# A change to a kernel

A Trainium2 kernel in Tile. Each change is traced through the code before it is run; then its result is given, and at the end why.

## The inputs

From the reference program:

~~~python
D_MODEL = 1024
BATCH = 1
SEQ = 1024
DEPTH = 1
MIX_WIDTH = D_MODEL
POOL_WIDTH = MIX_WIDTH // 2
POOL_WINDOWS = (2, 4, 8, 16)
N_POOL_GROUPS = len(POOL_WINDOWS)
POOL_GROUP_DIM = POOL_WIDTH // N_POOL_GROUPS
ATTN_WIDTH = MIX_WIDTH - POOL_WIDTH
HEAD_DIM = 64
N_ATTN_HEADS = ATTN_WIDTH // HEAD_DIM
DILATED_BRANCHES = ((128, 1), (512, 4), (2048, 16))
ATTN_BLOCK = 128
IN_WIDTH = POOL_WIDTH + 3 * ATTN_WIDTH
N_REL_BUCKETS = 32
REL_MAX_EXACT = N_REL_BUCKETS // 2
REL_MAX_DISTANCE = 2048
N_EXPERTS = 32
TOP_K = 4
D_EXPERT = D_MODEL
SWIGLU_LIMIT = 7.0
SWIGLU_ALPHA = 1.702
MOE_BLOCK = 128
PLE_DIM = 256
NORM_EPS = 1e-6
NEG_INF = -1e30
kernel_name = "hybrid_pool_dilated_attn_moe_ple"
_drawn_inputs = setup_inputs
def setup_inputs(seed: int = 0) -> dict:
    key = jax.random.key(seed)
    ks = jax.random.split(key, 24)
    f32 = jnp.float32
    nrm = lambda k, shape, s: jax.random.normal(k, shape, f32) * s
    gain = lambda k, shape: 1.0 + 0.05 * jax.random.normal(k, shape, f32)
    return {
        "x": nrm(ks[0], (BATCH, SEQ, D_MODEL), 1.0),
        "p": nrm(ks[1], (DEPTH, BATCH, SEQ, PLE_DIM), 1.0),
        "g_mix": gain(ks[2], (DEPTH, D_MODEL)),
        "w_in": nrm(ks[3], (DEPTH, D_MODEL, IN_WIDTH), D_MODEL ** -0.5),
        "w_pool": nrm(ks[4], (DEPTH, N_POOL_GROUPS, POOL_GROUP_DIM, POOL_GROUP_DIM), POOL_GROUP_DIM ** -0.5),
        "pool_scale": gain(ks[5], (DEPTH, POOL_WIDTH)),
        "rel_bias": nrm(ks[6], (N_REL_BUCKETS, N_ATTN_HEADS), 0.5),
        "w_out": nrm(ks[7], (DEPTH, MIX_WIDTH, D_MODEL), MIX_WIDTH ** -0.5),
        "g_ffn": gain(ks[8], (DEPTH, D_MODEL)),
        "w_router": nrm(ks[9], (DEPTH, D_MODEL, N_EXPERTS), D_MODEL ** -0.5),
        "b_router": nrm(ks[10], (DEPTH, N_EXPERTS), 0.01),
        "w_gate_up": nrm(ks[11], (DEPTH, N_EXPERTS, D_MODEL, 2 * D_EXPERT), D_MODEL ** -0.5),
        "b_gate_up": nrm(ks[12], (DEPTH, N_EXPERTS, 2 * D_EXPERT), 0.01),
        "w_down": nrm(ks[13], (DEPTH, N_EXPERTS, D_EXPERT, D_MODEL), D_EXPERT ** -0.5),
        "b_down": nrm(ks[14], (DEPTH, N_EXPERTS, D_MODEL), 0.01),
        "g_ple": gain(ks[15], (DEPTH, D_MODEL)),
        "w_ple_gate": nrm(ks[16], (DEPTH, D_MODEL, D_MODEL), D_MODEL ** -0.5),
        "w_ple_proj": nrm(ks[17], (DEPTH, PLE_DIM, D_MODEL), PLE_DIM ** -0.5),
        "g_final": gain(ks[18], (D_MODEL,)),
    }
def setup_inputs(seed=0):
    import zlib
    import numpy as np
    out = dict(_drawn_inputs(seed))
    spreads = {}
    factors = {'b_gate_up': 8.0, 'b_down': 8.0, 'g_ple': 7.58}
    for name, (base, spread) in spreads.items():
        noise = np.random.default_rng([zlib.crc32(name.encode()), seed]).standard_normal(out[name].shape)
        drawn = base * np.exp(spread * noise) if base else spread * noise
        out[name] = __import__('jax').numpy.asarray(drawn.astype(out[name].dtype))
    for name, factor in factors.items():
        out[name] = (out[name] * factor).astype(out[name].dtype)
    return out
~~~

## The kernel

This version passes the check below. Parts that the changes do not touch are left out, as marked.

~~~python
import math
from contextlib import ExitStack
import numpy as np
import concourse.bass as bass
import concourse.tile as tile
from concourse import mybir
from concourse.bass import ds
from concourse._compat import with_exitstack
F32 = mybir.dt.float32
F32R = mybir.dt.float32r
BF = mybir.dt.bfloat16
I32 = mybir.dt.int32
U32 = mybir.dt.uint32
AF = mybir.ActivationFunctionType
OP = mybir.AluOpType
AX = mybir.AxisListType
PSUM = bass.MemoryType.PSUM
DRAM = bass.MemoryType.DRAM
D = 1024
T = 1024
NT = T // 128
NK = D // 128
NH = 8
NE = 32
# ... lines 25 to 37 stand in the diff
MAXROWS = 128 + 32 * max(REM)
def distance_tables():
    y = np.arange(RLEN)
    dist = 1023 - y
    n = np.maximum(dist, 1).astype(np.float32)
    large = 16 + (np.log(n / np.float32(16)) / np.float32(math.log(2048 / 16)) * np.float32(16)).astype(np.int32)
    bucket = np.where(dist < 16, dist, np.minimum(large, NBUCKET - 1))
    mult = np.zeros(RLEN, np.int32)
    for window, dil in ((128, 1), (512, 4), (2048, 16)):
        mult += (dist >= 0) & (dist <= window) & (dist % dil == 0)
    onehot = np.zeros((NBUCKET, RLEN), np.float32)
    ok = mult > 0
    onehot[bucket[ok], y[ok]] = -1.0
    add = np.full((1, RLEN), BIG, np.float32)
    add[0, ok] = -np.log(mult[ok].astype(np.float64)).astype(np.float32)
    return onehot, add
def row_bc(ap_1d, n, parts=128):
    return bass.AP(tensor=ap_1d.tensor, offset=ap_1d.offset, ap=[[0, parts], [1, n]])
@with_exitstack
def layer(ctx, tc, x, p, g_mix, w_in, w_pool, pool_scale, rel_bias, w_out, g_ffn, w_router,
          b_router, w_gate_up, b_gate_up, w_down, b_down, g_ple, w_ple_gate, w_ple_proj, g_final,
          onehot, addm, out, dbg=None):
    nc = tc.nc
    pe, act, dve, pool, sp = nc.tensor, nc.scalar, nc.vector, nc.gpsimd, nc.sync
    x, p, out = x[0], p[0, 0], out[0]
    w_in, w_out, w_router = w_in[0], w_out[0], w_router[0]
    w_gate_up, b_gate_up, w_down, b_down = w_gate_up[0], b_gate_up[0], w_down[0], b_down[0]
    w_ple_gate, w_ple_proj = w_ple_gate[0], w_ple_proj[0]
    consts = ctx.enter_context(tc.tile_pool(name="consts", bufs=1, side="left"))
    dr = ctx.enter_context(tc.tile_pool(name="dr", bufs=1, space=DRAM))
    ctx.enter_context(tc.manual_schedule())
    io = consts.tile([128, 128], I32, name="io")
# ... lines 70 to 75 stand in the diff
        pe.matmul(ps, wl, xh, start=False, stop=stop)
    def split(hi, lo, src):
        act.activation(hi, src, AF.Copy)
        dve.tensor_tensor(lo, src, hi.bitcast(F32), OP.subtract)
    def rstd_of(pl, ss):
        v = pl.tile([128, 1], F32, name="rv", bufs=3)
        dve.tensor_scalar(v, ss, 1.0 / D, 1e-6, op0=OP.mult, op1=OP.add)
        s = pl.tile([128, 1], F32, name="rs", bufs=3)
# ... lines 84 to 87 left out
        dve.scalar_tensor_tensor(a, r, v, r, op0=OP.mult, op1=OP.mult)
        dve.tensor_scalar(a, a, -0.5, 1.5, op0=OP.mult, op1=OP.add)
# ... lines 90 to 115 left out
    raw, wh, wl = {}, {}, {}
    def load_w(key, src, shape):
        raw[key] = stg.tile([128, 1024], F32, name="wr", bufs=min(3, nstg))
        sp.dma_start(raw[key].rearrange("p (k c) -> p k c", k=shape[0]), src)
    def split_w(key, shape):
        h = stg.tile([128, 1024], F32R, name="wh", bufs=nstg)
        l = stg.tile([128, 1024], F32R, name="wl", bufs=nstg)
        split(h, l, raw.pop(key))
        wh[key] = h.rearrange("p (k c) -> p k c", k=shape[0])
        wl[key] = l.rearrange("p (k c) -> p k c", k=shape[0])
# ... lines 126 to 172 left out
    stg_p = tc.tile_pool(name="stg2", bufs=1, side="right", reuse_waits="tile")
# ... lines 174 to 181 left out
    pool.iota(cnt, pattern=[[1, 16]], base=1, channel_multiplier=0, allow_small_or_imprecise_dtypes=True)
# ... lines 183 to 209 left out
        for half in range(2):
# ... lines 211 to 219 left out
    def window(g):
        u = ut[g % 2]
        src, w = u, 1
        a = 0
        while w < 2 << g:
            dst = ut[2 + a % 2]
            lo = 2 * w - 1
            dve.tensor_tensor(dst[:, lo:], src[:, lo:], src[:, lo - w:16 + T - w], OP.add)
            src, w, a = dst, 2 * w, a + 1
# ... lines 229 to 235 left out
        for half in range(2):
# ... lines 237 to 240 left out
    order = [0, 1, 2, 3, 4, 8, 5, 9, 6, 10, 7, 11]
# ... lines 242 to 287 left out
    mixb_p = tc.tile_pool(name="mixb", bufs=1, side="left", reuse_waits="tile")
    mixb = mixb_p.__enter__()
    mixB = mixb.tile([128, 4, T], F32, name="mixB")
    at_p = tc.tile_pool(name="at", bufs=1, side="right", reuse_waits="tile")
    at = at_p.__enter__()
# ... lines 293 to 301 left out
    SE, LS, ET, ON = {}, {}, {}, {}
# ... lines 303 to 325 left out
    def t_unit(u):
# ... lines 327 to 330 left out
        for s in range(2):
            se = SE.pop((u, s))
            for j0 in range(0, i + 1, 4):
# ... lines 334 to 337 left out
                dst = ET[u // 2, s][:, j0:j1, (i % 2) * 128:(i % 2) * 128 + 128]
# ... lines 339 to 379 left out
        if u >= 8 and u < 32 and u % 4 == 2:
            split_wo((u - 8) // 4)
            load_wo((u - 8) // 4 + 2)
        if 1 <= u <= 32:
            t_unit(u - 1)
        if u >= 2 and u % 2 == 1 or u == 33:
            pv((u - 3) // 2)
    split_wo(6)
# ... lines 388 to 394 stand in the diff
    psC = psC_p.__enter__()
    acc = dr.tile([T + MAXROWS, D], F32, name="acc")
    h2d = dr.tile([T + MAXROWS, D], F32, name="h2d")
    gffn = f3.tile([128, D], F32, name="gffn")
    act.dma_start(gffn, row_bc(g_ffn, D))
    wrt = f3.tile([128, NK, NE], F32, name="wrt")
# ... lines 401 to 411 stand in the diff
        sp.dma_start(xr[i], x[i * 128:(i + 1) * 128, :])
        h = f3.tile([128, NK, 128], F32R, name="mh", bufs=2)
        l = f3.tile([128, NK, 128], F32R, name="ml", bufs=2)
        for n, m in ((0, mixA), (1, mixB)):
            split(h[:, 4 * n:4 * n + 4, :], l[:, 4 * n:4 * n + 4, :], m[:, :, i * 128:(i + 1) * 128])
        ms[i] = (h, l)
    def out_gemm(i):
        ps1[i] = psC.tile([128, 2, 512], F32, name="x1", bufs=2)
        h, l = ms.pop(i)
        for k in range(NK):
            t = wo[k // 2]
            for b in range(2):
                s = slice(512 * b, 512 * b + 512)
                mm3(ps1[i][:, b, :], h[:, k, :], l[:, k, :], t[:, 2 * (k % 2), s], t[:, 2 * (k % 2) + 1, s],
                    k == 0, k == NK - 1)
    def out_tail(i):
        r0 = slice(i * 128, (i + 1) * 128)
        x1 = f3.tile([128, D], F32, name="x1", bufs=2)
        dve.tensor_tensor(x1, ps1.pop(i).rearrange("p b c -> p (b c)"), xr.pop(i), OP.add)
        sp.dma_start(acc[r0, :], x1)
        y = f3.tile([128, D], F32, name="y2", bufs=2)
        ss = f3.tile([128, 1], F32, name="ss", bufs=2)
        act.activation(y, x1, AF.Square, accum_out=ss)
        r = rstd_of(f3, ss)
# ... lines 436 to 443 stand in the diff
    LG = None if dbg is None else f3.tile([128, NT, NE], F32, name="LG")
    def route(i):
        y = Y2.pop(i)
        yT = f3.tile([128, NK, 128], F32, name="yT", bufs=2)
        for b in range(2):
            t = psC.tile([128, 4, 128], F32, name="t", bufs=2)
            for k in range(4):
                pe.transpose(t[:, k, :], y[:, (4 * b + k) * 128:(4 * b + k + 1) * 128], ident)
            act.activation(yT[:, 4 * b:4 * b + 4, :], t, AF.Copy)
        lp = psC.tile([128, NE], F32, name="lp", bufs=1)
        for k in range(NK):
            pe.matmul(lp, yT[:, k, :], wrt[:, k, :], start=(k == 0), stop=(k == NK - 1))
        lg = f3.tile([128, NE], F32, name="lg", bufs=2)
        dve.tensor_tensor(lg, lp, brt, OP.add)
# ... lines 458 to 466 left out
        dve.tensor_tensor(EQ[:, i], iota32[:, None, :].to_broadcast([128, 4, NE]),
                          f8[:, :, None].to_broadcast([128, 4, NE]), OP.is_equal)
        with nc.allow_low_precision(reason="zeros and ones"):
            dve.tensor_reduce(msk[:, i, :], EQ[:, i].rearrange("p k e -> p e k"), axis=AX.X, op=OP.add)
    prep_tile(0)
    for i in range(NT):
        if i + 1 < NT:
            prep_tile(i + 1)
        out_gemm(i)
        if i:
            route(i - 1)
        out_tail(i)
# ... lines 479 to 506 stand in the diff
        pe.matmul(pp[:, i + 1:, :], ones, msk[:, i:i + 1, :].to_broadcast([128, NT - 1 - i, NE]),
                  start=False, stop=False)
    pe.matmul(pp, tri, msk, start=False, stop=True)
    pc = psC.tile([128, NE], F32, name="lp", bufs=1)
    for i in range(NT):
        pe.matmul(pc, ones, msk[:, i, :], start=(i == 0), stop=(i == NT - 1))
# ... lines 513 to 522 stand in the diff
    dve.scalar_tensor_tensor(kcol, pk, 32.0, rcol, op0=OP.mult, op1=OP.add)
    above = rt.tile([NE, NE], F32, name="above")
    dve.tensor_scalar(above, krow, kcol, None, op0=OP.is_gt)
    rank = rt.tile([NE, 1], F32, name="rank")
    dve.tensor_reduce(rank, above, axis=AX.X, op=OP.add)
    perm = rt.tile([NE, NE], F32, name="perm")
    dve.tensor_scalar(perm, rank_row, rank, None, op0=OP.is_equal)
    cntc = rt.tile([NE, 2], F32, name="cntc")
    dve.tensor_copy(cntc[:, 0:1], pcol[:NE])
# ... lines 532 to 535 left out
    order = rt.tile([1, NE], I32, name="order")
# ... lines 537 to 572 left out
    pv_ = psC.tile([128, NT, NE], F32, name="x1", bufs=2)
    pg_ = psC.tile([128, NT, NE], F32, name="x1", bufs=2)
# ... lines 575 to 582 left out
    with nc.allow_low_precision(reason="exact parts"):
        dve.tensor_copy(aux[:, :, :, 1], pcol[:, :, None].to_broadcast([128, NT, NE]))
        pool.memset(aux[:, :, :, 2], 1.0)
        g = f3.tile([128, NT, NE], F32, name="gp")
        dve.tensor_copy(g, pg_)
        for c in range(3, 6):
            dve.tensor_copy(aux[:, :, :, c], g)
            if c < 5:
                dve.tensor_tensor(g, g, aux[:, :, :, c], OP.subtract)
    if dbg is not None and "rt" in dbg:
        sp.dma_start(dbg["lg"].rearrange("(i p) e -> p i e", p=128), LG)
        sp.dma_start(dbg["rt"], place)
        sp.dma_start(dbg["order"], order)
        sp.dma_start(dbg["spill"], spill)
        sp.dma_start(dbg["h2"], h2d[:T])
# ... lines 598 to 654 stand in the diff
    for s in range(NE + 1):
        if s < NE:
            chunks += [("g", s, k) for k in range(NK)]
        if s:
            chunks += [("d", s - 1, k) for k in range(4)]
    expert = {}
    raws, parts = {}, {}
    def load_chunk(c):
        kind, s, k = chunks[c]
        if s not in expert:
            expert[s] = sp.value_load(order[0:1, s:s + 1], min_val=0, max_val=NE - 1)
        e = expert[s]
        raws[c] = wp.tile([128, 2048], F32, name="raw", bufs=5)
        if kind == "g":
            sp.dma_start(raws[c], w_gate_up[ds(e, 1), k * 128:(k + 1) * 128, :].rearrange("a p c -> p (a c)"))
# ... lines 670 to 680 stand in the diff
        oh = mo.tile([128, NT, 128 + 128 * max(REM)], BF, name="oh", bufs=1)
        for i in range(NT):
            dve.tensor_scalar(oh[:, i, :w], slots[:, :w], place[:, i, s:s + 1], None, op0=OP.is_equal)
        S[s]["oh"] = oh
        sel = mo.tile([64, 128], F32R, name="sel", bufs=4)
        dve.tensor_copy(sel, perm2[:, s:s + 1].to_broadcast([64, 128]))
        S[s]["sel"] = sel
        if REM[s]:
            sel4 = mo.tile([128, 128], F32R, name="sel4", bufs=4)
            dve.tensor_scalar(sel4, blk, perm4[:, s:s + 1], None, op0=OP.mult)
            S[s]["sel4"] = sel4
    def lists(s):
        oh = S[s].pop("oh")
        n = 1 + REM[s]
        ps = psM.tile([128, 8, 6], F32, name="m", bufs=1)
        for b in range(n):
            for i in range(NT):
                pe.matmul(ps[:, b, :], oh[:, i, 128 * b:128 * b + 128], aux[:, i, s, :],
                          start=(i == 0), stop=(i == NT - 1))
        for b in range(n):
            gate = mo.tile([128, 1], F32, name=f"gate{b}", bufs=4)
            dve.tensor_reduce(gate, ps[:, b, 3:6], axis=AX.X, op=OP.add)
            tok = mo.tile([128, 1], F32, name="tok", bufs=2)
            dve.tensor_reduce(tok, ps[:, b, 0:2], axis=AX.X, op=OP.add)
            no = mo.tile([128, 1], F32, name="no", bufs=2)
            dve.tensor_scalar(no, ps[:, b, 2:3], -1.0, 1.0, op0=OP.mult, op1=OP.add)
            idx = mo.tile([128, 1], I32, name=f"idx{b}", bufs=4)
            if b == 0:
                dve.scalar_tensor_tensor(idx, no, spare, tok, op0=OP.mult, op1=OP.add)
                xg = mo.tile([128, D], F32, name="xg", bufs=2)
                src = h2d
# ... lines 712 to 718 stand in the diff
            S[s][b] = (gate, idx, xg)
    def x_main(s, b):
        xg = S[s][0][2]
        if b == 0:
            S[s]["xh"] = mo.tile([128, NK, 128], F32R, name="xh", bufs=2)
            S[s]["xl"] = mo.tile([128, NK, 128], F32R, name="xl", bufs=2)
        t = psM.tile([128, 4, 128], F32, name="m", bufs=1)
        for k in range(4):
            pe.transpose(t[:, k, :], xg[:, (4 * b + k) * 128:(4 * b + k + 1) * 128], ident)
        split(S[s]["xh"][:, 4 * b:4 * b + 4, :], S[s]["xl"][:, 4 * b:4 * b + 4, :], t)
    def quarters(src, name):
# ... lines 730 to 736 stand in the diff
        for b in range(1, 1 + REM[s]):
            S[s]["xr", b] = quarters(S[s][b][2], "xr")
    def gu_bias(s):
        S[s]["gu"] = psM.tile([128, 4, 512], F32, name="gu", bufs=1)
# ... lines 741 to 750 stand in the diff
        for b in range(1, 1 + REM[s]):
            if k == 0:
                S[s]["gur", b] = psM.tile([128, 512], F32, name="r" if b == 1 else "d", bufs=1)
                for a in range(2):
                    pe.matmul(S[s]["gur", b], S[s]["sel4"], bgr[:, a], start=(a == 0), stop=False)
            for j in range(4):
                pe.matmul(S[s]["gur", b][32 * j:32 * j + 32, :], S[s]["xr", b][:, k, :], raw[:, :, j, :],
                          start=False, stop=(k == NK - 1))
    def swiglu(g, u, w):
        sg = mo.tile([128, 512], F32, name="sg", bufs=2)[:, :w]
        uc = mo.tile([128, w], F32, name=f"uc{w}", bufs=2)
        act.activation(sg, g, AF.Sigmoid, scale=1.702)
        act.activation(uc, u, AF.Identity, bias=1.0)
        dve.tensor_scalar(uc, uc, 8.0, -6.0, op0=OP.min, op1=OP.max)
        dve.scalar_tensor_tensor(uc, sg, c7, uc, op0=OP.min, op1=OP.mult)
        dve.scalar_tensor_tensor(uc, g, 7.0, uc, op0=OP.min, op1=OP.mult)
        return uc
    def act_main(s):
        gu = S[s]["gu"]
        S[s]["a"] = [swiglu(gu[:, f, :], gu[:, 2 + f, :], 512) for f in range(2)]
    def act_rem(s):
        for b in range(1, 1 + REM[s]):
            r = S[s]["gur", b]
            S[s]["ar", b] = swiglu(r[:, :256], r[:, 256:], 256)
    def a_main(s, f):
        if f == 0:
            S[s]["ah"] = mo.tile([128, NK, 128], F32R, name="ah", bufs=2)
            S[s]["al"] = mo.tile([128, NK, 128], F32R, name="al", bufs=2)
        t = psM.tile([128, 4, 128], F32, name="m", bufs=1)
        for k in range(4):
            pe.transpose(t[:, k, :], S[s]["a"][f][:, k * 128:(k + 1) * 128], ident)
        split(S[s]["ah"][:, 4 * f:4 * f + 4, :], S[s]["al"][:, 4 * f:4 * f + 4, :], t)
    def a_rem(s):
# ... lines 784 to 799 stand in the diff
        if REM[s] and kp == 0:
            S[s]["dr"] = psM.tile([128, 2, 256], F32, name="r", bufs=1)
            for a in range(2):
                pe.matmul(S[s]["dr"][:, :REM[s], :], S[s]["sel4"],
                          bdr[:, a:a + 1, :].to_broadcast([128, REM[s], 256]), start=(a == 0), stop=False)
        for b in range(1, 1 + REM[s]):
            for kk in range(2):
                k = 2 * kp + kk
                for j in range(4):
                    pe.matmul(S[s]["dr"][32 * j:32 * j + 32, b - 1, :], S[s]["atr", b][:, k, :],
                              raw[:, kk, 256 * j:256 * j + 256], start=False,
                              stop=(k == NK - 1 and b == REM[s]))
    def add_rows(dst, idx, src):
        pool.indirect_dma_start(out=dst, out_offset=bass.IndirectOffsetOnAxis(ap=idx[:, :1], axis=0),
                                in_=src, in_offset=None, compute_op=OP.add)
    def y_out(s):
        gate, idx, _ = S[s][0]
        y = mo.tile([128, D], F32, name="y", bufs=2)
        act.activation(y, S[s]["d"].rearrange("p b c -> p (b c)"), AF.Copy, scale=gate)
# ... lines 819 to 879 stand in the diff
            nb = nc.values_load(spill[0:1, ds(i, 1)], min_val=0, max_val=T // 128)
            with tc.For_i(0, nb, 1):
                e = sp.value_load(order[0:1, ds(i, 1)], min_val=0, max_val=NE - 1)
                col = mo.tile([128, NT], F32, name="col", bufs=1)
                dve.tensor_tensor(col[:, :, None], place[:, :, ds(i, 1)],
                                  base[:, None, ds(i, 1)].to_broadcast([128, NT, 1]), OP.subtract)
                dve.tensor_scalar(base[:, ds(i, 1)], base[:, ds(i, 1)], 128.0, None, op0=OP.add)
                ax = mo.tile([128, NT, 6], BF, name="ax", bufs=1)
                dve.tensor_copy(ax[:, :, None, :], aux[:, :, ds(i, 1), :])
                sel = mo.tile([64, 128], F32R, name="sel", bufs=4)
                dve.tensor_copy(sel, perm2[:, ds(i, 1)].to_broadcast([64, 128]))
                oh = mo.tile([128, NT, 128], BF, name="oh", bufs=1)
                for t in range(NT):
                    dve.tensor_scalar(oh[:, t, :], slots[:, :128], col[:, t:t + 1], None, op0=OP.is_equal)
# ... lines 894 to 903 left out
                dve.scalar_tensor_tensor(idx, no, spare, tok, op0=OP.mult, op1=OP.add)
                xg = mo.tile([128, D], F32, name="xg", bufs=2)
                pool.indirect_dma_start(out=xg, out_offset=None, in_=h2d,
                                        in_offset=bass.IndirectOffsetOnAxis(ap=idx[:, :1], axis=0))
                def turned(src):
                    d = mo.tile([128, NK, 128], F32, name="xh", bufs=2)
                    for b in range(2):
                        t4 = psM.tile([128, 4, 128], F32, name="m", bufs=1)
                        for k in range(4):
                            pe.transpose(t4[:, k, :], src(4 * b + k), ident)
                        act.activation(d[:, 4 * b:4 * b + 4, :], t4, AF.Copy)
                    return d
                xT = turned(lambda k: xg[:, k * 128:(k + 1) * 128])
                gu = psM.tile([128, 4, 512], F32, name="gu", bufs=1)
                for b in range(4):
                    pe.matmul(gu[:, b, :], sel, bgu[:, 512 * b:512 * b + 512], start=True, stop=False)
                for k in range(NK):
                    raw = wp.tile([128, 2048], F32, name="raw", bufs=5)
                    sp.dma_start(raw, w_gate_up[ds(e, 1), k * 128:(k + 1) * 128, :].rearrange("a p c -> p (a c)"))
                    for b in range(4):
                        pe.matmul(gu[:, b, :], xT[:, k, :], raw[:, 512 * b:512 * b + 512],
                                  start=False, stop=(k == NK - 1))
                a = [swiglu(gu[:, f, :], gu[:, 2 + f, :], 512) for f in range(2)]
                aT = turned(lambda k: a[k // 4][:, (k % 4) * 128:(k % 4) * 128 + 128])
                dn = psM.tile([128, 2, 512], F32, name="d", bufs=1)
                for b in range(2):
                    pe.matmul(dn[:, b, :], sel, bdn[:, 512 * b:512 * b + 512], start=True, stop=False)
                for kp in range(4):
                    raw = wp.tile([128, 2048], F32, name="raw", bufs=5)
                    sp.dma_start(raw.rearrange("p (k c) -> p k c", k=2),
                                 w_down[ds(e, 1), kp * 256:(kp + 1) * 256, :]
                                 .rearrange("a (k p) c -> p (a k) c", p=128))
                    for kk in range(2):
                        k = 2 * kp + kk
                        for b in range(2):
                            pe.matmul(dn[:, b, :], aT[:, k, :], raw[:, 1024 * kk + 512 * b:1024 * kk + 512 * b + 512],
                                      start=False, stop=(k == NK - 1))
# ... lines 941 to 947 stand in the diff
    psT_p = tc.tile_pool(name="psT", bufs=1, space=PSUM, reuse_waits="tile")
    psT = psT_p.__enter__()
    gple = tl.tile([128, D], F32, name="gple")
    act.dma_start(gple, row_bc(g_ple, D))
    gfin = tl.tile([128, D], F32, name="gfin")
    act.dma_start(gfin, row_bc(g_final, D))
    pgh = tl.tile([128, NK, D], F32R, name="pgh")
    pgl = tl.tile([128, NK, D], F32R, name="pgl")
    pjh = tl.tile([128, 2, D], F32R, name="pjh")
    pjl = tl.tile([128, 2, D], F32R, name="pjl")
    def load_tail(src, n, hi, lo):
        for k in range(n):
            raw = tl.tile([128, D], F32, name="praw", bufs=3)
            sp.dma_start(raw, src[k * 128:(k + 1) * 128, :])
# ... lines 962 to 973 left out
        dve.tensor_scalar(n, v.bitcast(I32), 1, None, op0=OP.arith_shift_right)
# ... lines 975 to 984 left out
        act.activation(dst, src, AF.Square, accum_out=ss)
        dve.scalar_tensor_tensor(dst, src, rsqrt(ss), gain, op0=OP.mult, op1=OP.mult)
# ... lines 987 to 1034 left out
def kernel(**inputs):
# ... lines 1036 to 1040 left out
    args = [nc.dram_tensor(n, a.shape, mybir.dt.from_np(a.dtype), kind="ExternalInput").ap()
            for n, a in arrays.items()]
    args.append(nc.dram_tensor("out_0", (1, T, D), F32, kind="ExternalOutput").ap())
# ... lines 1044 to 1047 left out
~~~

## The check

Each version is built for the chip and then run in the instruction-level simulator with its race detector on. The run must end, and the outputs must be finite and agree with the reference within bounds. A version can fail by a data race, a semaphore race, a deadlock, NaN or inf, wrong values, a read of memory that it has not written, or a refusal by the build. The simulator fills memory that was never written with NaN and refuses most reads of bytes that still belong to an earlier tile. Tile gives a tile its slot at its first write; tiles of one tag take their slots in the order in which the code first writes them, while other ready work may be reordered; a deadlock over slots is found when the kernel is built. The race detector takes semaphore waits and drains, with what follows from them, as order. Queue order serves between TensorE's matmuls and transposes, except in the row-tile case below; on another engine it does not order a compute instruction's write after an earlier compute instruction's read, whatever the distance. It also counts as data races, when nothing orders them, two engines on one PSUM bank and 32-partition quadrant, reads included; two matmuls from different row tiles of one tiling mode into one bank and quadrant; and two Pool instructions in which different Q7 cores both read or both write the same 16 partitions, the cores being counted from each operand's start partition. A wait on an engine's compute instruction covers its earlier compute instructions. Most reads of SBUF or PSUM bytes last written under another tensor's name are refused, padding included.

## Change 1, to the kernel above

~~~diff
--- before.py
+++ after.py
@@ -25,13 +25,13 @@
 NBUCKET = 32
 RLEN = 1152
 BIG = 1e30
-RANKS_2, RANKS_1 = 3, 20
+RANKS_2, RANKS_1 = 1, 18
 def processing_order():
     big, small = list(range(RANKS_1)), list(range(RANKS_1, NE))
     order = []
     for s in range(NE):
-        take_big = len(big) * (NE - s) >= 0 and (s * RANKS_1 // NE < (s + 1) * RANKS_1 // NE)
-        order.append(big.pop(0) if take_big else small.pop(0))
+        more = (s + 1) * RANKS_1 // NE > s * RANKS_1 // NE
+        order.append(big.pop(0) if more else small.pop(0))
     return order
 RANK = processing_order()
 REM = [2 if r < RANKS_2 else 1 if r < RANKS_1 else 0 for r in RANK]
@@ -70,6 +70,8 @@
     pool.iota(io, pattern=[[1, 128]], base=0, channel_multiplier=-1)
     ident = consts.tile([128, 128], F32, name="ident")
     dve.tensor_scalar(ident, io, 0.0, None, op0=OP.is_equal)
+    iota32 = consts.tile([128, NE], F32, name="iota32")
+    pool.iota(iota32, pattern=[[1, NE]], base=0, channel_multiplier=0, allow_small_or_imprecise_dtypes=True)
     def mm3(ps, wh, wl, xh, xl, start, stop):
         pe.matmul(ps, wh, xh, start=start, stop=False)
         pe.matmul(ps, wh, xl, start=False, stop=False)
@@ -388,7 +390,8 @@
     split_wo(7)
     for q in (psB_p, at_p, v_p):
         q.__exit__(None, None, None)
-    rt_p = tc.tile_pool(name="rt", bufs=1, side="left")
+    rt_p = tc.tile_pool(name="rt", bufs=1, side="right", reuse_waits="tile")
+    rt = rt_p.__enter__()
     f3_p = tc.tile_pool(name="f3", bufs=1, side="right", reuse_waits="tile")
     f3 = f3_p.__enter__()
     psC_p = tc.tile_pool(name="psC", bufs=1, space=PSUM, reuse_waits="tile")
@@ -401,11 +404,84 @@
     act.dma_start(wrt, w_router.rearrange("(k p) e -> p k e", p=128))
     brt = f3.tile([128, NE], F32, name="brt")
     act.dma_start(brt, row_bc(b_router, NE))
-    zero = f3.tile([MAXROWS // 2, D], F32, name="zero")
+    zero = f3.tile([128, D], F32, name="x1", bufs=2)[:MAXROWS // 2]
     pool.memset(zero, 0.0)
     for t in (acc, h2d):
         for a in range(2):
             act.dma_start(t[T + a * (MAXROWS // 2):T + (a + 1) * (MAXROWS // 2), :], zero)
+    tri = rt.tile([128, 128], BF, name="tri")
+    dve.tensor_scalar(tri, io, 0.0, None, op0=OP.is_gt)
+    ones = rt.tile([128, 128], BF, name="ones")
+    dve.memset(ones, 1.0)
+    zb = rt.tile([128, 1, NE], BF, name="zb")
+    dve.memset(zb, 0.0)
+    pcol = rt.tile([128, 1], F32, name="pcol")
+    pool.iota(pcol, pattern=[[0, 1]], base=0, channel_multiplier=1, allow_small_or_imprecise_dtypes=True)
+    rank_row = rt.tile([NE, NE], F32, name="rank_row")
+    base = rt.tile([128, NE], F32, name="base")
+    for s in range(NE):
+        pool.memset(rank_row[:, s:s + 1], float(RANK[s]))
+        pool.memset(base[:, s:s + 1], float(128 + 32 * REM[s]))
+    ev = rt.tile([NE, 128], F32, name="ev")
+    rep2 = rt.tile([NE, 64], F32, name="rep2")
+    rep4 = rt.tile([NE, 128], F32, name="rep4")
+    pool.iota(ev, pattern=[[0, 4], [1, 32]], base=0, channel_multiplier=-1, allow_small_or_imprecise_dtypes=True)
+    dve.tensor_scalar(rep2, ev[:, :64], 0.0, None, op0=OP.is_equal)
+    ev4 = rt.tile([NE, 128], F32, name="ev4")
+    pool.iota(ev4, pattern=[[1, 32], [0, 4]], base=0, channel_multiplier=-1, allow_small_or_imprecise_dtypes=True)
+    dve.tensor_scalar(rep4, ev4, 0.0, None, op0=OP.is_equal)
+    rrow = rt.tile([NE, NE], F32, name="rrow")
+    dve.tensor_scalar(rrow, iota32[:NE], -1.0, 31.0, op0=OP.mult, op1=OP.add)
+    rcol = rt.tile([NE, 1], F32, name="rcol")
+    dve.tensor_scalar(rcol, pcol[:NE], -1.0, 31.0, op0=OP.mult, op1=OP.add)
+    slots = rt.tile([128, 128 + 128 * max(REM)], BF, name="slots")
+    pool.iota(slots[:, :128], pattern=[[1, 128]], base=0, channel_multiplier=0,
+              allow_small_or_imprecise_dtypes=True)
+    for n in range(max(REM)):
+        pool.iota(slots[:, 128 + 128 * n:256 + 128 * n], pattern=[[0, 4], [1, 32]], base=128 + 32 * n,
+                  channel_multiplier=0, allow_small_or_imprecise_dtypes=True)
+    spare = rt.tile([128, 1], F32, name="spare")
+    dve.tensor_scalar(spare, pcol, float(T), None, op0=OP.add)
+    blk = rt.tile([128, 128], F32, name="blk")
+    quart = rt.tile([128, 1], F32, name="quart")
+    sparer = rt.tile([128, max(REM)], F32, name="sparer")
+    bt = rt.tile([128, 128], I32, name="bt")
+    pool.iota(bt, pattern=[[0, 128]], base=0, channel_multiplier=1)
+    qa = rt.tile([128, 128], I32, name="qa")
+    dve.tensor_scalar(qa, bt, 3, None, op0=OP.bitwise_and)
+    qi = rt.tile([128, 1], I32, name="qi")
+    dve.tensor_scalar(qi, bt[:, 0:1], 5, None, op0=OP.arith_shift_right)
+    dve.tensor_copy(quart, qi)
+    dve.tensor_scalar(qi, bt[:, 0:1], 31, None, op0=OP.bitwise_and)
+    for n in range(max(REM)):
+        dve.tensor_copy(sparer[:, n:n + 1], qi)
+        dve.tensor_scalar(sparer[:, n:n + 1], sparer[:, n:n + 1], float(T + 128 + 32 * n), None, op0=OP.add)
+    pool.iota(bt, pattern=[[1, 4], [0, 32]], base=0, channel_multiplier=0)
+    dve.tensor_tensor(blk, qa, bt, OP.is_equal)
+    c7 = rt.tile([128, 1], F32, name="c7")
+    dve.memset(c7, 7.0)
+    act.activation(c7, c7, AF.Sigmoid, scale=1.702)
+    bgu = rt.tile([64, 2, D], F32R, name="bgu")
+    bdn = rt.tile([64, D], F32R, name="bdn")
+    for n in range(3):
+        dst = bgu[:, n] if n < 2 else bdn
+        src = b_gate_up[:, n * D:(n + 1) * D] if n < 2 else b_down
+        b0 = f3.tile([128, D], F32, name="y2", bufs=2)[:64]
+        act.dma_start(b0[:NE], src)
+        act.dma_start(b0[NE:], src)
+        act.activation(dst, b0, AF.Copy)
+        dve.tensor_tensor(dst[NE:], b0[NE:], dst[NE:].bitcast(F32), OP.subtract)
+    bgu = bgu.rearrange("p a c -> p (a c)")
+    bgr = rt.tile([128, 2, 512], F32R, name="bgr")
+    bdr = rt.tile([128, 2, 256], F32R, name="bdr")
+    b0 = f3.tile([128, D], F32, name="y2", bufs=2)
+    for n in range(2):
+        act.dma_start(b0[:, 256 * n:256 * n + 256],
+                      bass.AP(tensor=b_gate_up.tensor, offset=b_gate_up.offset + n * D,
+                              ap=[[2 * D, NE], [256, 4], [1, 256]]))
+    act.dma_start(b0[:, 512:768], b_down.rearrange("e (j c) -> (e j) c", c=256))
+    split(bgr[:, 0], bgr[:, 1], b0[:, :512])
+    split(bdr[:, 0], bdr[:, 1], b0[:, 512:768])
     xr, ms, ps1, Y2 = {}, {}, {}, {}
     def prep_tile(i):
         xr[i] = f3.tile([128, D], F32, name="xr", bufs=2)
@@ -436,8 +512,6 @@
         dve.scalar_tensor_tensor(y, x1, r, gffn, op0=OP.mult, op1=OP.mult)
         sp.dma_start(h2d[r0, :], y)
         Y2[i] = y
-    iota32 = consts.tile([128, NE], F32, name="iota32")
-    pool.iota(iota32, pattern=[[1, NE]], base=0, channel_multiplier=0, allow_small_or_imprecise_dtypes=True)
     V4 = f3.tile([128, NT, 4], F32, name="V4")
     EQ = f3.tile([128, NT, 4, NE], F32, name="EQ")
     msk = f3.tile([128, NT, NE], BF, name="msk")
@@ -479,28 +553,8 @@
     route(NT - 1)
     for q in (mixb_p, qk_p, mixa_p):
         q.__exit__(None, None, None)
-    rt = rt_p.__enter__()
-    tri = rt.tile([128, 128], BF, name="tri")
-    dve.tensor_scalar(tri, io, 0.0, None, op0=OP.is_gt)
-    ones = rt.tile([128, 128], BF, name="ones")
-    dve.memset(ones, 1.0)
-    zb = rt.tile([128, 1, NE], BF, name="zb")
-    dve.memset(zb, 0.0)
-    pcol = rt.tile([128, 1], F32, name="pcol")
-    pool.iota(pcol, pattern=[[0, 1]], base=0, channel_multiplier=1, allow_small_or_imprecise_dtypes=True)
-    rank_row = rt.tile([NE, NE], F32, name="rank_row")
-    base = rt.tile([128, NE], F32, name="base")
-    for s in range(NE):
-        pool.memset(rank_row[:, s:s + 1], float(RANK[s]))
-        pool.memset(base[:, s:s + 1], float(128 + 32 * REM[s]))
-    ev = rt.tile([NE, 128], F32, name="ev")
-    rep2 = rt.tile([NE, 64], F32, name="rep2")
-    rep4 = rt.tile([NE, 128], F32, name="rep4")
-    pool.iota(ev, pattern=[[0, 4], [1, 32]], base=0, channel_multiplier=-1, allow_small_or_imprecise_dtypes=True)
-    dve.tensor_scalar(rep2, ev[:, :64], 0.0, None, op0=OP.is_equal)
-    ev4 = rt.tile([NE, 128], F32, name="ev4")
-    pool.iota(ev4, pattern=[[1, 32], [0, 4]], base=0, channel_multiplier=-1, allow_small_or_imprecise_dtypes=True)
-    dve.tensor_scalar(rep4, ev4, 0.0, None, op0=OP.is_equal)
+    mo_p = tc.tile_pool(name="mo", bufs=1, side="left", reuse_waits="tile")
+    mo = mo_p.__enter__()
     pp = psC.tile([128, NT, NE], F32, name="x1", bufs=2)
     pe.matmul(pp, ones, zb.to_broadcast([128, NT, NE]), start=True, stop=False)
     for i in range(NT - 1):
@@ -513,10 +567,6 @@
     pk = psC.tile([NE, 1], F32, name="pk", bufs=1)
     for i in range(NT):
         pe.matmul(pk, msk[:, i, :], ones[:, :1], start=(i == 0), stop=(i == NT - 1))
-    rrow = rt.tile([NE, NE], F32, name="rrow")
-    dve.tensor_scalar(rrow, iota32[:NE], -1.0, 31.0, op0=OP.mult, op1=OP.add)
-    rcol = rt.tile([NE, 1], F32, name="rcol")
-    dve.tensor_scalar(rcol, pcol[:NE], -1.0, 31.0, op0=OP.mult, op1=OP.add)
     krow = rt.tile([NE, NE], F32, name="krow")
     dve.scalar_tensor_tensor(krow, pc[:NE], 32.0, rrow, op0=OP.mult, op1=OP.add)
     kcol = rt.tile([NE, 1], F32, name="kcol")
@@ -598,57 +648,10 @@
         sp.dma_start(dbg["x1"], acc[:T])
     for q in (psC_p, f3_p):
         q.__exit__(None, None, None)
-    mo_p = tc.tile_pool(name="mo", bufs=1, side="left", reuse_waits="tile")
-    mo = mo_p.__enter__()
     wp_p = tc.tile_pool(name="wp", bufs=1, side="right", reuse_waits="tile")
     wp = wp_p.__enter__()
     psM_p = tc.tile_pool(name="psM", bufs=1, space=PSUM, reuse_waits="tile")
     psM = psM_p.__enter__()
-    slots = mo.tile([128, 128 + 128 * max(REM)], BF, name="slots")
-    pool.iota(slots[:, :128], pattern=[[1, 128]], base=0, channel_multiplier=0,
-              allow_small_or_imprecise_dtypes=True)
-    for n in range(max(REM)):
-        pool.iota(slots[:, 128 + 128 * n:256 + 128 * n], pattern=[[0, 4], [1, 32]], base=128 + 32 * n,
-                  channel_multiplier=0, allow_small_or_imprecise_dtypes=True)
-    spare = mo.tile([128, 1], F32, name="spare")
-    dve.tensor_scalar(spare, pcol, float(T), None, op0=OP.add)
-    blk = mo.tile([128, 128], F32, name="blk")
-    quart = mo.tile([128, 1], F32, name="quart")
-    sparer = mo.tile([128, max(REM)], F32, name="sparer")
-    bt = mo.tile([128, 128], I32, name="bt")
-    pool.iota(bt, pattern=[[0, 128]], base=0, channel_multiplier=1)
-    qa = mo.tile([128, 128], I32, name="qa")
-    dve.tensor_scalar(qa, bt, 3, None, op0=OP.bitwise_and)
-    qi = mo.tile([128, 1], I32, name="qi")
-    dve.tensor_scalar(qi, bt[:, 0:1], 5, None, op0=OP.arith_shift_right)
-    dve.tensor_copy(quart, qi)
-    dve.tensor_scalar(qi, bt[:, 0:1], 31, None, op0=OP.bitwise_and)
-    for n in range(max(REM)):
-        dve.tensor_copy(sparer[:, n:n + 1], qi)
-        dve.tensor_scalar(sparer[:, n:n + 1], sparer[:, n:n + 1], float(T + 128 + 32 * n), None, op0=OP.add)
-    pool.iota(bt, pattern=[[1, 4], [0, 32]], base=0, channel_multiplier=0)
-    dve.tensor_tensor(blk, qa, bt, OP.is_equal)
-    c7 = mo.tile([128, 1], F32, name="c7")
-    dve.memset(c7, 7.0)
-    act.activation(c7, c7, AF.Sigmoid, scale=1.702)
-    bgu = mo.tile([64, 2 * D], F32R, name="bgu")
-    bdn = mo.tile([64, D], F32R, name="bdn")
-    for n, (dst, src, w) in enumerate(((bgu, b_gate_up, 2 * D), (bdn, b_down, D))):
-        b0 = wp.tile([64, w], F32, name="raw", bufs=5)
-        act.dma_start(b0[:NE], src)
-        act.dma_start(b0[NE:], src)
-        act.activation(dst, b0, AF.Copy)
-        dve.tensor_tensor(dst[NE:], b0[NE:], dst[NE:].bitcast(F32), OP.subtract)
-    bgr = mo.tile([128, 2, 512], F32R, name="bgr")
-    bdr = mo.tile([128, 2, 256], F32R, name="bdr")
-    b0 = wp.tile([128, 2, 256], F32, name="raw", bufs=5)
-    for e4_ in range(2):
-        act.dma_start(b0[:, e4_, :], bass.AP(tensor=b_gate_up.tensor, offset=b_gate_up.offset + e4_ * D,
-                                             ap=[[2 * D, NE], [256, 4], [1, 256]]))
-    split(bgr[:, 0], bgr[:, 1], b0.rearrange("p a c -> p (a c)"))
-    b0 = wp.tile([128, 256], F32, name="raw", bufs=5)
-    act.dma_start(b0, b_down.rearrange("e (j c) -> (e j) c", c=256))
-    split(bdr[:, 0], bdr[:, 1], b0)
     acc4 = acc.rearrange("r (j c) -> (r j) c", c=256)
     h2d4 = h2d.rearrange("r (j c) -> (r j) c", c=256)
     chunks = []
@@ -670,11 +673,12 @@
         else:
             sp.dma_start(raws[c].rearrange("p (k c) -> p k c", k=2),
                          w_down[ds(e, 1), k * 256:(k + 1) * 256, :].rearrange("a (k p) c -> p (a k) c", p=128))
-    def split_chunk(c):
-        h = wp.tile([128, 2048], F32R, name="wh", bufs=3)
-        l = wp.tile([128, 2048], F32R, name="wl", bufs=3)
-        split(h, l, raws[c])
-        parts[c] = (h, l)
+    def split_half(n):
+        c, half = divmod(n, 2)
+        h = wp.tile([128, 1024], F32R, name="wh", bufs=7)
+        l = wp.tile([128, 1024], F32R, name="wl", bufs=7)
+        split(h, l, raws[c][:, 1024 * half:1024 * half + 1024])
+        parts[n] = (h, l)
     S = [dict() for _ in range(NE)]
     def onehots(s):
         w = 128 + 128 * REM[s]
@@ -712,7 +716,7 @@
             else:
                 dve.scalar_tensor_tensor(tok, no, sparer[:, b - 1:b], tok, op0=OP.mult, op1=OP.add)
                 dve.scalar_tensor_tensor(idx, tok, 4.0, quart, op0=OP.mult, op1=OP.add)
-                xg = mo.tile([128, 256], F32, name="xgr", bufs=4)
+                xg = mo.tile([128, 256], F32, name="xgr", bufs=3)
                 src = h2d4
             pool.indirect_dma_start(out=xg, out_offset=None, in_=src,
                                     in_offset=bass.IndirectOffsetOnAxis(ap=idx[:, :1], axis=0))
@@ -730,7 +734,7 @@
         t = psM.tile([128, 2, 4, 32], F32, name="m", bufs=1)
         for c in range(2):
             pe.transpose(t[:, c].rearrange("p j t -> p (j t)"), src[:, 128 * c:128 * c + 128], ident)
-        d = mo.tile([128, 4, 2, 32], F32, name=name, bufs=4)
+        d = mo.tile([128, 4, 2, 32], F32, name=name, bufs=3)
         act.activation(d.rearrange("p j c t -> p c j t"), t, AF.Copy)
         return d.rearrange("p j c t -> p (j c) t")
     def x_rem(s):
@@ -741,10 +745,10 @@
         for b in range(4):
             pe.matmul(S[s]["gu"][:, b, :], S[s]["sel"], bgu[:, 512 * b:512 * b + 512], start=True, stop=False)
     def gu_chunk(s, k, c):
-        h, l = parts[c]
         xh, xl = S[s]["xh"], S[s]["xl"]
         for b in range(4):
-            w = slice(512 * b, 512 * b + 512)
+            h, l = parts[2 * c + b // 2]
+            w = slice(512 * (b % 2), 512 * (b % 2) + 512)
             mm3(S[s]["gu"][:, b, :], xh[:, k, :], xl[:, k, :], h[:, w], l[:, w], False, k == NK - 1)
     def gu_rem(s, k, c):
         raw = raws[c].rearrange("p (g j c) -> p g j c", g=2, j=4)
@@ -784,16 +788,16 @@
         for b in range(1, 1 + REM[s]):
             S[s]["atr", b] = quarters(S[s]["ar", b], "atr")
     def down_chunk(s, kp, c):
-        h, l = (w.rearrange("p (k c) -> p k c", k=2) for w in parts[c])
         if kp == 0:
             S[s]["d"] = psM.tile([128, 2, 512], F32, name="d", bufs=1)
             for b in range(2):
                 pe.matmul(S[s]["d"][:, b, :], S[s]["sel"], bdn[:, 512 * b:512 * b + 512], start=True, stop=False)
         for kk in range(2):
             k = 2 * kp + kk
+            h, l = parts[2 * c + kk]
             for b in range(2):
                 w = slice(512 * b, 512 * b + 512)
-                mm3(S[s]["d"][:, b, :], S[s]["ah"][:, k, :], S[s]["al"][:, k, :], h[:, kk, w], l[:, kk, w],
+                mm3(S[s]["d"][:, b, :], S[s]["ah"][:, k, :], S[s]["al"][:, k, :], h[:, w], l[:, w],
                     False, k == NK - 1)
     def down_rem(s, kp, c):
         raw = raws[c].rearrange("p (k c) -> p k c", k=2)
@@ -819,61 +823,13 @@
         add_rows(acc, idx, y)
         for b in range(1, 1 + REM[s]):
             gate, idx, _ = S[s][b]
-            y = mo.tile([128, 256], F32, name="yr", bufs=3)
+            y = mo.tile([128, 256], F32, name="yr", bufs=2)
             act.activation(y, S[s]["dr"][:, b - 1, :], AF.Copy, scale=gate)
             add_rows(acc4, idx, y)
         S[s].clear()
-    LOADS, SPLITS = 4, 2
+    LOADS, SPLITS = 4, 5
     for c in range(LOADS):
         load_chunk(c)
-    onehots(0)
-    lists(0)
-    for c in range(SPLITS):
-        split_chunk(c)
-    for b in range(2):
-        x_main(0, b)
-    x_rem(0)
-    onehots(1)
-    lists(1)
-    for c, (kind, s, k) in enumerate(chunks):
-        if c + LOADS < len(chunks):
-            load_chunk(c + LOADS)
-        if c + SPLITS < len(chunks):
-            split_chunk(c + SPLITS)
-        if kind == "g":
-            if k == 0:
-                gu_bias(s)
-            gu_chunk(s, k, c)
-            if k == 0 and s > 1:
-                y_out(s - 2)
-            gu_rem(s, k, c)
-            if s + 1 < NE:
-                if k in (1, 3):
-                    x_main(s + 1, k // 2)
-                if k == 4:
-                    x_rem(s + 1)
-            if s + 2 < NE:
-                if k == 4:
-                    onehots(s + 2)
-                if k == 6:
-                    lists(s + 2)
-            if k == NK - 1:
-                act_main(s)
-                act_rem(s)
-        else:
-            down_chunk(s, k, c)
-            down_rem(s, k, c)
-            if s + 1 < NE:
-                if k in (1, 2):
-                    a_main(s + 1, k - 1)
-                if k == 3:
-                    a_rem(s + 1)
-        if kind == "g" and k == NK - 1 and s == 0:
-            for f in range(2):
-                a_main(0, f)
-            a_rem(0)
-        if kind == "d" and k == 3 and s >= NE - 2:
-            y_out(s)
     total = nc.values_load(spill[0:1, NE:NE + 1], min_val=0, max_val=4 * T // 128 + NE)
     with tc.If(total > 0):
         with tc.For_i(0, NE, 1) as i:
@@ -941,7 +897,59 @@
                 y = mo.tile([128, D], F32, name="y", bufs=2)
                 act.activation(y, dn.rearrange("p b c -> p (b c)"), AF.Copy, scale=gate)
                 add_rows(acc, idx, y)
-    for q in (psM_p, wp_p, mo_p, rt_p):
+    onehots(0)
+    lists(0)
+    for n in range(SPLITS):
+        split_half(n)
+    for b in range(2):
+        x_main(0, b)
+    x_rem(0)
+    onehots(1)
+    lists(1)
+    for c, (kind, s, k) in enumerate(chunks):
+        if c + LOADS < len(chunks):
+            load_chunk(c + LOADS)
+        for n in range(2 * c + SPLITS, 2 * c + SPLITS + 2):
+            if n < 2 * len(chunks):
+                split_half(n)
+        if kind == "g":
+            if k == 0:
+                gu_bias(s)
+            gu_chunk(s, k, c)
+            if k == 0 and s > 1:
+                y_out(s - 2)
+            gu_rem(s, k, c)
+            if s + 1 < NE:
+                if k in (1, 3):
+                    x_main(s + 1, k // 2)
+                if k == 4:
+                    x_rem(s + 1)
+            if s + 2 < NE:
+                if k == 4:
+                    onehots(s + 2)
+                if k == 6:
+                    lists(s + 2)
+            if k == NK - 1:
+                act_main(s)
+                act_rem(s)
+        else:
+            down_chunk(s, k, c)
+            if k == 1:
+                down_rem(s, 0, c - 1)
+            if k:
+                down_rem(s, k, c)
+            if s + 1 < NE:
+                if k in (1, 2):
+                    a_main(s + 1, k - 1)
+                if k == 3:
+                    a_rem(s + 1)
+        if kind == "g" and k == NK - 1 and s == 0:
+            for f in range(2):
+                a_main(0, f)
+            a_rem(0)
+        if kind == "d" and k == 3 and s >= NE - 2:
+            y_out(s)
+    for q in (psM_p, wp_p, rt_p, mo_p):
         q.__exit__(None, None, None)
     tl_p = tc.tile_pool(name="tl", bufs=1, side="left", reuse_waits="tile")
     tl = tl_p.__enter__()
~~~

### Trace

1. Hunks in order.
- `RANKS_2, RANKS_1` go from 3, 20 to 1, 18; `more` replaces `take_big`. Touches `RANK`, `REM`, `base`.
- `iota32` moves up in `consts`.
- `rt` moves to the right side and opens before `f3`.
- `zero` takes tag `x1`. Constants and bias tiles move into `rt`; bias staging takes tag `y2`; `bgu` becomes [64, 2, D].
- The old `iota32` and `rt` blocks go; `mo` opens earlier; `rrow`, `rcol` move.
- `split_half` replaces `split_chunk`: `wh`, `wl` are [128, 1024] with `bufs=7`.
- `xgr` 4 to 3, `xr` and `atr` 4 to 3, `yr` 3 to 2.
- `gu_chunk`, `down_chunk` index `parts` by half.
- `SPLITS` = 5; the main loop moves behind `tc.If(total > 0)`; `down_rem(s, 0, c - 1)` is deferred to k = 1.
- Exit order becomes `psM_p, wp_p, rt_p, mo_p`.

2. Order and capacity. The first clause of `take_big` was always true, so `more` equals it. With 18: s=0 gives 0 > 0, small, `RANK[0]`=18, REM 0. s=1 gives 36//32=1 > 0, rank 0, REM 2. s=2 gives 1 > 1, small. s=3 gives 2 > 1, rank 1, REM 1. s=7 gives 4 > 3 and s=8 gives 5 > 4, two adjacent positions with REM 1. s=31 gives 18 > 17, REM 1. `max(REM)` stays 2, so `MAXROWS` = 192 and `zero` has 96 rows, within 128. Capacities are 192, 160 and 128 against a mean of 4096/32 = 128 tokens. An expert above its capacity goes to the spill block, so `total > 0` is now more likely. The lines that form `spill` are left out.

3. Moved constants. Inputs are `io`, `iota32`, `pcol` and DRAM biases, each written before its first read; `iota32` now precedes `rrow`. `zero` is the first `x1` tile of `f3`; its four DMA reads wait on nothing later, and `out_tail(1)` reuses its slot after them. Tag `y2` has two slots and receives four `b0` tiles, each read at once by `act.activation` and `dve.tensor_tensor`, before `out_tail(0)`. Is any unwritten byte read? The [:64] tiles are filled by two 32-row DMAs over all D columns. The last `b0` is written in columns 0:768 and read in `[:, :512]` and `[:, 512:768]`. Layout is gate 256, up 256, as the former `b0.rearrange("p a c -> p (a c)")` gave. `bgu[:, 0]` holds columns 0:D and `bgu[:, 1]` D:2D, so the flattened view matches. In `dst[NE:]` and `b0[NE:]` both inputs start at partition 32, the same quadrant, which the Trainium skill's page "VectorE: DVE Perf Modes" requires of two SBUF inputs.

4. Pool order. Right side opens `rt`, `f3`, closes `f3`, opens `wp`, closes `wp`, `rt`. Left opens `mo` after `mixb`, `qk`, `mixa` close. Nesting holds per side. `rt` now lies on bytes just freed by `vp` and `at`, and carries `reuse_waits="tile"`, as `mo` does.

5. Space. Front phase: `rt` is now live beside `f3`. It adds `bgu` 8192, `bdn` 4096, `bgr` 4096, `bdr` 2048 bytes and small tiles, about 24 KiB; `zero` gives back 4096. The sizes of `wo`, `mixA` and the rest of `rt` are left out, so no total can be formed. Expert phase: `wp` goes from 40960 + 49152 to 40960 + 57344 bytes, +8192. `xgr`, `xr`, `atr`, `yr` each lose 1024, so the net growth is 4096 bytes.

6. Halves. Trip c splits 2c+5 and 2c+6; the prologue splits 0 to 4. Trip 0 reads halves 0, 1 and splits 5, 6: seven tiles, seven slots. Trip 1 splits 7, 8 into the slots of 0, 1, read in trip 0. Half 2c+6 belongs to chunk c+3, loaded in trip c-1. There are 384 chunks; trip 381 splits 767, the last. For a gate chunk, bank b reads half b//2, columns 512(b%2), which is raw column 512b. For a down chunk, half kk is row block kk. Both match the former indexing.

7. Raw slots with the deferred read. `raw` has five slots; trip c loads chunk c+4, which follows chunk c-1. At a down trip with k = 1, `down_rem(s, 0, c - 1)` still reads `raws[c-1]`, and stands after `load_chunk(c + LOADS)` in the code. First case with REM > 0: chunks are g0 0..7, g1 8..15, d0 16..19, g2 20..27, d1 28..31. Trip 29 loads chunk 33 while 28 to 32 are held. Is this a cycle? Chunk 33's DMA must wait for the release of 28. That release needs the matmuls of `down_rem(1, 0, 28)`. They need `atr` of s=1 (made in trip 19), the `r` bank and `down_chunk(1, 1, 29)` ahead of them on TensorE, which needs halves 58, 59, split in trips 26 and 27. On ScalarE and VectorE, trip 29 splits halves 63, 64 of chunks 31, 32, both loaded. Chunk 33 is first read by half 66 in trip 30, after the release. The `r` bank is freed by `act_rem(1)`, issued before the down chunks. SP only waits; nothing it holds back feeds the release. No cycle. Within `dr`, the bias matmul with `start=(a == 0)` still comes first, and kp runs 0, 1, 2, 3.

8. Reduced buffers. `xgr`: `lists(s + 2)` at g s k6, read by `x_rem` at g s+1 k4; the next `lists` follows at k6. At most two are live, or two written after two are released. `xr` of s+1 is written at g s k4 while `xr` of s is read to k7: REM[s] + REM[s+1] is at most 2, as for (0,1), (1,2), (7,8). `atr` of s+1 is written at d s k3 after `down_rem(s, 3, c)`. `yr` needs two for s=1, each read by its own `add_rows`. All fit.

9. Spill block first. It reads `place`, `aux`, `base`, `perm2`, `slots`, `spare`, `c7`, `bgu`, `bdn`, `h2d`, all written earlier. It changes only `base`, which the main loop does not read. `acc` receives additive rows, so order is immaterial apart from rounding; each spill row is a token of this expert or a distinct `spare` row. New situation: `load_chunk(0..3)` precede the `If`, so four of five `raw` slots are held across it, and the block allocates `raw` twelve times. One slot is free. Each block `raw` is read by matmuls that need `xT`, `sel` and PSUM tags `gu`, `d`, `m`, none held yet since `onehots(0)` comes later. The loads serialise through one slot without a cycle. The four held tiles are written before the block and read after it. The register `expert[0]` is also loaded before it; the Trainium skill does not say how registers fare across such a block. Lines 894 to 903 are left out. The `mo` tags in the block (`oh`, `sel`, `xg`, `xh`, `y`, `sg`, `uc512`) are released inside it before the main loop writes them.

10. Weighing. No printed line gives a certain fault. The riskiest new access is `raws[c-1]` read in trip c after `load_chunk(c + LOADS)`; it is closed by the split range `2 * c + SPLITS` to `2 * c + SPLITS + 1`, which reaches only chunk c+3 and leaves the waiting load unneeded until the next trip. Next come the single free `raw` slot inside the `If`, and the front-phase space, which cannot be summed. A refusal for space or a slot deadlock remains possible, but a pass is expected.

Verdict before the run: it passes the check (chance of passing: 62 in 100).

### Result

The version deadlocked.

~~~text
DeadlockException: Deadlock detected!
Tile raw_4168 (needed by I-4065, BassTileConditionalBlock from kernel.py::834) is waiting for a slot of tag 'raw' (without tag= or offset=, a tile's tag is its name) of pool 'wp' (bufs=5); only 4 of that tag's slots are held (by raw_4043, raw_4045, raw_4047, raw_4049), but this control-flow block can't start until as many are free as its body uses.
If the tiles on a line above must be live at the same time, raise bufs= for their tag or give some of them another tag.
  line 1052, in kernel: with tile.TileContext(nc) as tc:
~~~

## Trying a fix

The message names the `tc.If(total > 0)` block, which needs slots of tag `raw` in pool `wp`; `bufs=5`, and `raw_4043`, `raw_4045`, `raw_4047`, `raw_4049` hold four. These are the tiles of `load_chunk(0)` to `load_chunk(3)`. A block is admitted whole: its body writes 8 + 4 = 12 `raw` tiles, more than the one slot left, so all five should be free first. The four are released only by the splits and `gu_rem` behind the block, which closes the cycle. Moving the main loop behind the `If` set this off, since the loads stayed in front. The repair leaves the tag empty at the block. Loading after it needs no further space, unlike more slots. No other tag of the block has a printed holder there: `onehots(0)`, `lists(0)` and the splits come later.

~~~diff
--- before.py
+++ after.py
@@ -828,7 +828,4 @@
             add_rows(acc4, idx, y)
         S[s].clear()
-    LOADS, SPLITS = 4, 5
-    for c in range(LOADS):
-        load_chunk(c)
     total = nc.values_load(spill[0:1, NE:NE + 1], min_val=0, max_val=4 * T // 128 + NE)
     with tc.If(total > 0):
@@ -898,4 +895,7 @@
                 act.activation(y, dn.rearrange("p b c -> p (b c)"), AF.Copy, scale=gate)
                 add_rows(acc, idx, y)
+    LOADS, SPLITS = 4, 5
+    for c in range(LOADS):
+        load_chunk(c)
     onehots(0)
     lists(0)
~~~

At the block `raw` then has 0 of 5 slots held, and the block's own tiles are released before chunk 0 takes one. `expert[0]` is now loaded behind the block too. No byte is added. The build stopped before the run, so faults may still hide: first writes of `wp`, `mo` and `psM` tiles inside the block on bytes of closed pools, and the main loop's `raws[c-1]` read behind a load. Both look ordered, and a pass is expected. Chance of passing: 77 in 100.

The patched version passed the check.

The run confirms that the slot conflict was the fault and that this check finds no second one behind it; the version was not run on a chip. The patch cures the fault. It gives up the prefetch ahead of the block. "released only by the splits and `gu_rem`" is too wide: chunks 0 to 3 belong to s = 0, `REM[0]` is 0, so the splits alone read them. The seven half-tile slots each of `wh` and `wl`, empty there, could hold at most three of the four chunks ahead of the block; this is untested.

## Why change 1 failed

The deciding rule comes from the message: a control-flow block "can't start until as many are free as its body uses". The message does not print the number needed; it shows only that the one free slot is not enough.

The passing kernel had the same `raw` allocations in the prefetch loop and in the block. There the block followed the main loop, so every `raw` tile had been read and released before it.

On a chip. The build stops while the instructions are being ordered, so no program exists and nothing reaches a chip.

The trace in hindsight. Step 9 found the place: "four of five `raw` slots are held across it, and the block allocates `raw` twelve times. One slot is free." It then went wrong: "The loads serialise through one slot without a cycle." That assumes slots are handed out tile by tile inside the block, as in straight-line code. The block as a whole waits for its slots on entry.

Step 10 carried the error on. Its "No printed line gives a certain fault" was false, since the prefetch loop, the `If` and the body's two `raw` allocations are all printed. It also ranked "the single free `raw` slot inside the `If`" below the deferred read of `raws[c-1]`. The patched version leaves `down_rem(s, 0, c - 1)` and the early `rt` pool untouched and passes, so neither was a fault under this check. The counts in steps 2, 5, 6 and 7 hold on recount.

To carry over. When a control-flow block comes to stand between the first write of a tile and its last reader, as here between a prefetch and its splits, count for each tag the body allocates how many slots are free on entry. The free ones must be as many as the body uses, or all of the tag's slots where the body uses more than the tag has, if the body uses none of the tiles that already hold slots, as here. Twelve allocations could cycle through five free slots here, but the block was not admitted with one free slot.
